# A change to a kernel

A Trainium2 kernel in raw Bass. Each change is traced through the code before it is run; then its result is given, and at the end why.

## The inputs

From the reference program:

~~~python
D_MODEL = 1024
BATCH = 1
SEQ = 1024
DEPTH = 2
DEC_BATCH = 8
DEC_SEQ = 1
PAST_LEN = 8192
PAGE_SIZE = 128
N_EVEN = (DEPTH + 1) // 2
N_ODD = DEPTH // 2
D_MIX = D_MODEL
D_HALF = D_MIX // 2
H_A = 4
DV_A = D_HALF // H_A
DK_A = DV_A // 2
GLA_RANK = 16
GLA_TAU = 16.0
H_B = 4
DV_B = D_HALF // H_B
DK_B = DV_B // 2
ROPE_BASE = 10000.0
H_C = 4
DK_C = D_HALF // H_C
DV_C = D_HALF // H_C
D_RG = D_HALF
RG_BLOCKS = 8
RG_BW = D_RG // RG_BLOCKS
RG_C = 8.0
CONV_W = 4
D_FF = (8 * D_MODEL + 3 * 256 - 1) // (3 * 256) * 256
CHUNK = 64
EPS = 1e-6
EVEN_SIZES = (H_A * DK_A, H_A * DK_A, H_A * DV_A, D_HALF, GLA_RANK,
              H_B * DK_B, H_B * DK_B, H_B * DV_B, D_HALF)
ODD_SIZES = (H_C * DK_C, H_C * DK_C, H_C * DV_C, H_C, H_C, H_C * DV_C, D_RG, D_RG)
D_IN_EVEN = sum(EVEN_SIZES)
D_IN_ODD = sum(ODD_SIZES)
kernel_name = "hybrid_gla_retnet_mlstm_rglru_step"
~~~

The reference program's inputs, by name, type and shape:

~~~text
x_prompt: float32 [1, 1024, 1024]
x_sample: float32 [8, 1, 1024]
state_gla: float32 [1, 8, 4, 64, 128]
state_ret: float32 [1, 8, 4, 64, 128]
state_mlstm_C: float32 [1, 8, 4, 128, 128]
state_mlstm_n: float32 [1, 8, 4, 128]
state_mlstm_m: float32 [1, 8, 4]
state_rglru_h: float32 [1, 8, 512]
state_rglru_conv: float32 [1, 8, 3, 512]
norm_mix: float32 [2, 1024]
norm_ffn: float32 [2, 1024]
norm_final: float32 [1024]
even_w_in: float32 [1, 1024, 3088]
even_w_lr: float32 [1, 16, 256]
even_b_lr: float32 [1, 256]
even_gn_gla: float32 [1, 512]
even_gn_ret: float32 [1, 512]
even_w_out: float32 [1, 1024, 1024]
odd_w_in: float32 [1, 1024, 3080]
ml_b_i: float32 [1, 4]
ml_b_f: float32 [1, 4]
odd_gn_ml: float32 [1, 512]
rg_conv_w: float32 [1, 4, 512]
rg_conv_b: float32 [1, 512]
rg_w_r: float32 [1, 8, 64, 64]
rg_b_r: float32 [1, 512]
rg_w_i: float32 [1, 8, 64, 64]
rg_b_i: float32 [1, 512]
rg_lam: float32 [1, 512]
odd_w_out: float32 [1, 1024, 1024]
ffn_w_up: float32 [2, 1024, 5632]
ffn_w_down: float32 [2, 2816, 1024]
~~~

## The kernel

This version passes the check below. Parts that the changes do not touch are left out, as marked.

~~~python
from contextlib import ExitStack
import numpy as np
import concourse.bass as bass
from concourse import mybir
F32 = mybir.dt.float32
F32R = mybir.dt.float32r
ALU = mybir.AluOpType
ACT = mybir.ActivationFunctionType
P = 128
D = 1024
KT = D // P
TP = 1024
NS = 8
NT = TP + NS
DFF = 2816
NF = DFF // P
NG = NF // 2
EPS = 1e-6
TAU = 16.0
HD = 128
DK = 64
# ... lines 22 to 25 left out
A, B = 0, 1
W = (512, 520)
C = 128
NC = 4
R0, R1, REF = 31, 95, 63
B_IN, B_OUT, B_FFN = 0, 24, 32
NB = B_FFN + 3 * NF
PC = {}
def _columns():
    at = 0
# ... lines 36 to 39 left out
        at += n
    return at
# ... lines 42 to 55 stand in the diff
                    add(("nrv", N_FFN[L, X]))
                add(("up", L, X, g, q))
                if q % 2:
                    add(("hh", L, X, g, q // 2))
                if q == 2:
                    add(("hl", L, X, g, 0))
                for s in at.get((g, q), ()):
# ... lines 63 to 71 stand in the diff
                        for s in at.get((g, 4), ()):
# ... lines 73 to 103 stand in the diff
            for ph in range(3):
                g, q = places[ph]
                at.setdefault((g + places[3][c], q), []).append((kind, X, c, ph))
        at.setdefault((places[0][0] + places[3][NC], places[0][1]), []).append((kind, X, NC, 0))
        return at
    def out(L, X, n, after):
        for m in range(KT):
            add(("out", L, X, m))
            if m:
                add(("xs", n, m - 1))
            for s in after.get(m, ()):
                add(s)
        add(("xs", n, KT - 1))
    def merge(*ds):
        at = {}
        for d in ds:
            for k, v in d.items():
                at.setdefault(k, []).extend(v)
        return at
    def mix(L, X):
        return [("mx", L, X, h) for h in range(8)]
# ... lines 125 to 166 left out
    at = {}
# ... lines 168 to 199 left out
        at = {}
# ... lines 201 to 207 left out
    def rows(X):
        return {(0, 0): [("r1", X, 0)], (0, 1): [("r1", X, 1)], (0, 2): [("r1", X, 2)], (1, 0): [("p1", X)]}
    projections(A, 4, recurrent(A))
    ffn(0, B, 5, merge(rows(A), scan("s1", A, ((0, 2), (0, 4), (1, 1), (1, 2, 4, 6, 8))),
                       {(9, 0): mix(1, A)[0:2], (9, 1): mix(1, A)[2:4], (9, 2): mix(1, A)[4:6], (9, 3): mix(1, A)[6:8]}))
    out(1, A, 6, {2: [("nrm", 5), ("nrv", 5)]})
# ... lines 214 to 227 stand in the diff
        it = order()
        self.u, self.bank, self.free, self.ev, self.evac = {}, {}, {}, {}, {}
        self.blocks, self.blk = [], {}
        used = [None] * 4
        count = {"D": 0, "A": 0}
        cur = 0
        n_units = 0
        src_first, src_end = [], []
        down = {}
        self.rs_end = {}
        rs_cur = {A: 0, B: 0}
        for x in it:
# ... lines 240 to 254 stand in the diff
            cur += nb
            self.u[x] = u
            self.bank[u] = b
            before = {"D": 0, "A": 0}
            for n in range(b, b + nb):
                if used[n] is not None:
                    e, c = self.ev[used[n]]
# ... lines 262 to 267 stand in the diff
            self.evac[x] = count[e]
            if k in ("sm", "in", "up"):
                rs_cur[X] = count[e]
            new = []
            if k == "sm":
                new = [("sm", x[1])]
            elif k == "in":
                new = [NB * x[1] + x[3]]
            elif k == "out":
                new = [NB * x[1] + B_OUT + x[3]]
# ... lines 278 to 292 stand in the diff
                    at = NB * x[1] + B_FFN + (8 + g * 6 if g < NG - 1 else 4 + (NG - 1) * 6)
                    new = [at, at + 1]
# ... lines 295 to 305 left out
        self.end = src_end
        self.n_units = n_units
        after = {}
# ... lines 309 to 318 left out
        assert sum(1 for x in out if x[0] == "w") == len(self.blocks)
    def done(self, x):
        return self.u[x] + 1
def build(nc, a, o):
    pl = Plan()
    ctx = ExitStack()
    with ctx:
        top = [nc.sbuf_base + (-nc.sbuf_base) % 64]
        def at(name, shape, dt, offset):
            return nc.alloc_sbuf_tensor_at(name, shape, dt, offset=offset, align_bytes=16)
# ... lines 329 to 335 left out
        U = KT * W[B] * 4
        RB = W[B] * 4
        rP, rQ, rSA, rSB = region(2 * U), region(2 * U), region(3 * U), region(3 * U)
        wreg = region(4 * 8192)
        wh = [at(f"wh{s}", [P, D], F32R, wreg + 8192 * s) for s in range(4)]
        wl = [at(f"wl{s}", [P, D], F32R, wreg + 8192 * s + 4096) for s in range(4)]
        wr = [at(f"wr{s}", [P, D], F32, wreg + 8192 * s + 4096) for s in range(4)]
        cc, par = sb("cc", NCC), sb("par", NPC)
        rs = [sb("rsA", W[A]), sb("rsB", W[B])]
# ... lines 345 to 347 left out
        S, Cn = at("S", [P, 512], F32, sreg), at("Cn", [P, 516], F32, sreg)
        mreg = region(4 * 180)
        kreg = region(4 * 40)
        xhA, xlA = at("xh0", [P, KT * W[A]], F32R, rP), at("xl0", [P, KT * W[A]], F32R, rP + U)
        xhB0, xlB0 = at("xh1", [P, KT * W[B]], F32R, rQ), at("xl1", [P, KT * W[B]], F32R, rQ + U)
# ... lines 353 to 358 stand in the diff
        hidh = at("hidh", [P, 4 * W[B]], F32R, rQ)
        hidl = at("hidl", [P, 4 * W[B]], F32R, rQ + 4 * RB)
        hf = at("hf", [P, 4 * W[B]], F32, rQ + 4 * RB)
# ... lines 362 to 364 left out
        for (L, X), b in sbase.items():
# ... lines 366 to 385 left out
        GS = tw("GS", 512, 27136)
# ... lines 387 to 392 left out
        vb = at("vb", [P, 8], F32, mreg + 688)
# ... lines 394 to 429 left out
        ps = ctx.enter_context(nc.psum_tensor("ps", [P, 8, 512], F32))
        def sem(name):
            return ctx.enter_context(nc.semaphore(name))
        s_w = [sem(f"w{s}") for s in range(4)]
        x_in = [sem(f"x_in{m}") for m in range(KT)]
        s_rsw = [sem(f"rsw{n}") for n in range(2)]
        s_prep = [sem(f"prep{X}") for X in (A, B)]
        s_ret = [sem(f"ret{X}") for X in (A, B)]
        s_rgc = [sem(f"rgc{X}") for X in (A, B)]
        (s_const, s_par, s_warm, s_smp, s_smp1, s_odd, s_st0, s_ss0, s_st1, s_ss1, s_rgo, s_y) = (sem(n) for n in (
# ... lines 440 to 445 stand in the diff
            "si", "sr", "hh", "hl", "ga", "mh", "ml", "fin"))
        (s_lf, s_ln, s_lg, s_fx, s_cos, s_rot, s_glr) = (sem(n) for n in ("lf", "ln", "lg", "fx", "cos", "rot", "glr"))
        (s_sc, s_tr, s_kt, s_o, s_kv, s_p, s_m, s_on, s_st, s_var, s_e, s_tok, s_std, s_qk, s_F) = (sem(n) for n in (
            "sc", "tr", "kt", "o", "kv", "p", "m", "on", "st", "var", "e", "tok", "std", "qk", "F"))
        (s_qt, s_pk, s_km, s_kvs, s_sf, s_sn, s_qo, s_q1, s_qm, s_q2, s_qm2, s_q3, s_q4, s_qx) = (sem(n) for n in (
            "qt", "pk", "km", "kvs", "sf", "sn", "qo", "q1", "qm", "q2", "qm2", "q3", "q4", "qx"))
        (s_ra, s_rb, s_rp, s_rc, s_re, s_pt, s_pa, s_pw) = (sem(n) for n in (
            "ra", "rb", "rp", "rc", "re", "pt", "pa", "pw"))
        (s_bc, s_ty, s_kt1, s_in, s_o1, s_ar, s_my, s_pp, s_y1, s_v1, s_d, s_tk1, s_it, s_s1) = (sem(n) for n in (
            "bc", "ty", "kt1", "in", "o1", "ar", "my", "pp", "y1", "v1", "d", "tk1", "it", "s1"))
        (s_xc, s_lam, s_lam2, s_th, s_rat, s_rsq, s_ru) = (sem(n) for n in ("xc", "lam", "lam2", "th", "rat", "rsq", "ru"))
# ... lines 457 to 465 stand in the diff
            return t[:, j * W[X]:(j + 1) * W[X]]
        def cut(ap, X):
            return ap if X == A else ap.rearrange("p (c w) -> p c w", c=2)
        def bank(b, X, first=0, end=P):
# ... lines 470 to 472 left out
        def heads(t, X, first, n, lo, hi, e=slice(0, P)):
# ... lines 474 to 481 left out
        def source_ready(eng, n, m):
            X = NORMS[n][0]
# ... lines 484 to 492 stand in the diff
            return 16 if L == 0 else 36
        def side_by_side(s):
# ... lines 495 to 503 left out
        def _(sp):
# ... lines 505 to 522 left out
            def transfer(name, m=None):
# ... lines 524 to 584 left out
                elif name == "smp1out":
                    sp.wait_ge(s_sn1, NS)
                    sp.dma_start(o["ss_odd"].rearrange("b p n -> p b n"),
# ... lines 588 to 593 stand in the diff
                    sp.wait_ge(s_unit, pl.done(("out", 0, A, KT - 1)))
                sp.wait_ge(s_evd, pl.evac["in", 0, X, j])
# ... lines 596 to 599 left out
            def final(m):
                sp.wait_ge(s_fin, m + 2)
                src = x[A][:].rearrange("p (m t) -> p m t", m=KT)
                sp.dma_start(o["yT"][:, m:m + 2, 0:W[A]], src[:, m:m + 2, :]).then_inc(s_y, 16)
            def final_half(c):
                src = x[B][:].rearrange("p (m t) -> p m t", m=KT)
                for m in range(0, KT, 2):
                    sp.wait_ge(s_fin, KT * (1 + c) + m + 2)
                    sp.dma_start(o["yT"][:, m:m + 2, 512 + 260 * c:772 + 260 * c],
                                 src[:, m:m + 2, 260 * c:260 * c + 260]).then_inc(s_y, 16)
            for k, *v in pl.items:
                if k == "w":
                    weights(v[0])
                elif k == "dma":
# ... lines 614 to 619 stand in the diff
                    final_half(v[0])
            sp.wait_ge(s_st0, 16)
            sp.wait_ge(s_ss0, 16)
            sp.wait_ge(s_st1, 32)
            sp.wait_ge(s_ss1, 48)
# ... lines 625 to 627 left out
        def _(pe):
            started = set()
            def banks_free(u):
                ge(pe, s_evd, pl.free[u]["D"])
                ge(pe, s_eva, pl.free[u]["A"])
            def weights_ready(u):
                for n in pl.blk[u]:
                    pe.wait_ge(s_hi, n + 1)
                    if n < 3:
                        pe.wait_ge(s_lod, n + 1)
                    else:
                        pe.wait_ge(s_lo, n - 2)
# ... lines 640 to 648 stand in the diff
                s, b = pl.blk[u][0] % 4, pl.bank[u]
                sh, sl = src
# ... lines 651 to 685 left out
            def on_x(u, X, n, cols):
                fresh = None
                if n not in started:
                    started.add(n)
                    fresh = lambda k: x_tile_ready(n, k)
                dense(u, X, cols, split_of(n), fresh)
            def on_mix(u, L, X):
# ... lines 693 to 728 stand in the diff
                pe.wait_ge(s_acce, 6)
                pe.matmul(ps[:, 6, 0:260], ones, rs[B][:, 0:260], start=True, stop=False)
# ... lines 731 to 926 left out
            for it in pl.items:
                k, *v = it
                u = pl.u.get(it)
                if it == ("sm", 0, A):
# ... lines 931 to 936 stand in the diff
                    norm_half_first()
                elif k == "nx":
# ... lines 939 to 983 left out
        def _(act):
            def weights_hi(n):
                w = block_cols(n)
                act.wait_ge(s_w[n % 4], 16 * (n // 4 + 1))
                raw, hi = wr[n % 4][:, 0:w], wh[n % 4][:, 0:w]
                if w == KT * 16:
                    raw, hi, _ = side_by_side(n % 4)
                act.activation(hi, raw, ACT.Copy).then_inc(s_hi, 1)
# ... lines 992 to 1002 stand in the diff
                ge(act, s_acc, KT * (n - 1) + m - 1)
                act.activation(sq[m % 2][:, 0:W[X]], src, ACT.Square).then_inc(s_sq, 1)
            def x_first(m):
                act.wait_ge(x_in[m], 16)
                act.activation(tile(xhA, m, A), tile(xraw[A], m, A), ACT.Copy, scale=pcol("gmix0", m)).then_inc(s_xh, 1)
# ... lines 1008 to 1010 left out
            def half_square(c, m):
# ... lines 1012 to 1014 left out
                act.wait_ge(s_evd, pl.evac["dh", c, B, m])
                if c and m > 5:
                    act.wait_ge(s_nrme, 1)
# ... lines 1018 to 1023 stand in the diff
                if c == 0:
                    act.activation(rs[B][:, e], ps[:, 6, 0:260], ACT.Sqrt, bias=pcol("eps"), scale=1.0 / D).then_inc(s_rse, 1)
# ... lines 1026 to 1083 left out
            def mix_hi(L, X, h):
# ... lines 1085 to 1094 left out
                dst, src = tile(mixh[L, X], h, X), tile(vm[L, X], h, X)
                if L == 0 or h < 4:
                    act.activation(dst, src, ACT.Copy, scale=pcol(f"gn{L}", h)).then_inc(s_mh, 1)
                else:
                    act.activation(dst, src, ACT.Copy).then_inc(s_mh, 1)
            def hidden_gate(it, X, q):
                act.wait_ge(s_evd, pl.evac[it])
# ... lines 1102 to 1108 stand in the diff
                if i == 0:
                    act.wait_ge(s_ra, X + 1)
                    act.activation(BB[X][0:4, 0:W[X]], BB[X][0:4, 0:W[X]], ACT.Exp, scale=-1.0)
                    act.drain()
                    act.activation(BB[X][0:4, 0:W[X]], BB[X][0:4, 0:W[X]], ACT.Ln, bias=1.0).then_inc(s_rb, 1)
                elif i == 2 and X == B:
                    act.wait_ge(s_rc, 2)
                    act.activation(rsm[0:4, :], rsm[0:4, :], ACT.Exp).then_inc(s_re, 1)
            def mlstm_columns(X):
                act.wait_ge(s_pt, X + 1)
                src = ps[:, 4, :].rearrange("p (c r) -> p c r", c=NC)
# ... lines 1120 to 1174 left out
            for it in pl.items:
                k, *v = it
                if k == "w":
                    weights_hi(v[0])
                elif k == "x0":
# ... lines 1180 to 1185 stand in the diff
                    norm_half(v[0])
                elif k == "xs":
# ... lines 1188 to 1225 left out
        def _(pool):
            def weights_lo(n):
# ... lines 1228 to 1232 left out
                if w == KT * 16:
                    raw, hi, lo = side_by_side(n % 4)
                pool.tensor_tensor(lo, raw, hi.bitcast(F32), ALU.subtract).then_inc(s_lo, 1)
            def x_squares(n, m):
# ... lines 1237 to 1240 left out
                if m == 0:
                    ge(pool, s_evd, pl.rs_end[n])
# ... lines 1243 to 1248 stand in the diff
                    return
# ... lines 1250 to 1256 stand in the diff
            def rotate(X, q):
                j = (2, 3, 6, 7)[q]
                pool.wait_ge(s_prep[X], 64)
                pool.wait_ge(s_evd, pl.evac["in", 0, X, j])
# ... lines 1261 to 1331 left out
            def rows(X):
                pool.wait_ge(s_ra, X + 1)
                pool.memset(RW[X][:], 0.0)
                pool.tensor_copy(h3(sel[X][0:4, :]), bcast(ident[0:4, 0:4], P))
                pool.memset(vt[X][:].rearrange("p (h n) -> p h n", h=4)[:, :, HD:HD + 1], 1.0)
                pool.drain()
                pool.sem_inc(s_rp, 1)
# ... lines 1339 to 1355 left out
            for k, *v in pl.items:
                if k == "w":
# ... lines 1358 to 1363 stand in the diff
                    rotate(*v)
                elif k == "s0i":
# ... lines 1366 to 1382 left out
        def _(v):
            def by_rs(it, dst, X, scale=None):
                u = pl.u[it]
                v.wait_ge(s_unit, u + 1)
                src = bank(pl.bank[u], X)
                if scale is None:
                    mm = v.tensor_tensor(cut(dst, X), src, cut(rs[X][:], X), ALU.mult)
                else:
                    mm = v.scalar_tensor_tensor(cut(dst, X), src, scale, cut(rs[X][:], X), ALU.mult, ALU.mult)
# ... lines 1392 to 1398 stand in the diff
                if n == 1:
# ... lines 1400 to 1405 stand in the diff
                raw, hi, lo = wr[n][:, 0:w], wh[n][:, 0:w], wl[n][:, 0:w]
                if w == KT * 16:
                    raw, hi, lo = side_by_side(n)
                v.tensor_tensor(lo, raw, hi.bitcast(F32), ALU.subtract).then_inc(s_lod, 1)
# ... lines 1410 to 1562 left out
            def gla_sample_end(i):
# ... lines 1564 to 1572 left out
                else:
# ... lines 1574 to 1578 left out
                    v.tensor_tensor(osb[:], osb[:], ors[:], ALU.mult)
                    v.drain()
# ... lines 1581 to 1588 stand in the diff
                else:
                    v.tensor_tensor(lo, src, hi, ALU.subtract).then_inc(s_ml, 1)
            def accumulate(it, L, X, m):
# ... lines 1592 to 1594 left out
                v.wait_ge(s_unit, u + 1)
                t = cut(tile(x[X], m, X), X)
                v.tensor_tensor(t, bank(pl.bank[u], X), t, ALU.add).then_inc(s_evd, 1)
            def up(it, L, X, g, q, n):
                if q % 2 == 0:
# ... lines 1600 to 1605 stand in the diff
                    v.wait_ge(s_sr, n)
                    v.wait_ge(s_unit, u + 1)
                    t = (2 * (g % 2) + q // 2) * W[X]
                    v.tensor_tensor(cut(hf[:, t:t + W[X]], X), bank(pl.bank[u], X), cut(sq[q // 2][:, 0:W[X]], X),
                                    ALU.mult).then_inc(s_evd, 1)
# ... lines 1611 to 1614 left out
            def rows(X, i):
# ... lines 1616 to 1875 left out
            for it in pl.items:
# ... lines 1877 to 1879 left out
                elif k == "x0":
# ... lines 1881 to 1886 stand in the diff
                    norm_half_first()
# ... lines 1888 to 1966 left out
    half = DK // 2
# ... lines 1968 to 1980 left out
    blocks, small = [], []
    for L in range(2):
# ... lines 1983 to 2000 left out
        up, dn = i["ffn_w_up"][L], i["ffn_w_down"][L]
# ... lines 2002 to 2015 left out
    for L in range(2):
# ... lines 2017 to 2081 left out
    return tuple(np.ascontiguousarray(x) for x in out)
~~~

## The check

Each version is built for the chip and then run in the instruction-level simulator with its race detector on. The run must end, and the outputs must be finite and agree with the reference within bounds. A version can fail by a data race, a semaphore race, a deadlock, NaN or inf, wrong values, a read of memory that it has not written, or a refusal by the build. The simulator fills memory that was never written with NaN and refuses most reads of bytes that still belong to an earlier tile. The race detector takes semaphore waits and drains, with what follows from them, as order. Queue order serves between TensorE's matmuls and transposes, except in the row-tile case below; on another engine it does not order a compute instruction's write after an earlier compute instruction's read, whatever the distance. It also counts as data races, when nothing orders them, two engines on one PSUM bank and 32-partition quadrant, reads included; two matmuls from different row tiles of one tiling mode into one bank and quadrant; and two Pool instructions in which different Q7 cores both read or both write the same 16 partitions, the cores being counted from each operand's start partition. A wait on an engine's compute instruction covers its earlier compute instructions. Most reads of SBUF or PSUM bytes last written under another tensor's name are refused, padding included.

## Change 1, to the kernel above

~~~diff
--- before.py
+++ after.py
@@ -42,14 +42,18 @@
 NPC = _columns()
 CC_ID, CC_ONE, CC_MASK, NCC = 0, 128, 256, 384
 NORMS = ((A, "gmix0"), (B, "gmix0"), (A, "gffn0"), (A, "gmix1"), (B, "gffn0"), (B, "gmix1"), (A, "gffn1"),
-         (A, None), (B, "gffn1"), (B, None))
+         (B, "gffn1"), (A, None), (B, None))
+LAST = 7
 IN1 = (12, 13, 14, 15, 20, 21, 22, 23, 0, 1, 2, 3, 4, 5, 6, 7, 8, 9, 10, 11, 16, 17, 18, 19)
 N_IN = {(0, A): 0, (0, B): 1, (1, A): 3, (1, B): 5}
-N_FFN = {(0, A): 2, (0, B): 4, (1, A): 6, (1, B): 8}
+N_FFN = {(0, A): 2, (0, B): 4, (1, A): 6, (1, B): 7}
+PIECE = (0, 1, 4, 5, 6, 7, 3)
+PSTEP = (0, 0, 1, 1, 2, 2, 3)
+PAIRS = ((0, 2), (4, 6), (6, 8), (3, 4))
 def order():
     it = []
     add = it.append
-    def ffn(L, X, n_next, at, halves=False):
+    def ffn(L, X, n_next, at):
         for g in range(NG):
             for q in range(4):
                 if g == 0 and q == 0 and (L, X) in ((0, A), (1, B)):
@@ -63,9 +67,13 @@
                     add(s)
                 if g == 0 and q == 0 and (L, X) in ((0, A), (1, B)):
                     add(("nrm", N_FFN[L, X]))
+            for s in at.get((g, "end"), ()):
+                add(s)
             if g:
                 for m in range(KT):
                     add(("down", L, X, g - 1, m))
+                    for s in at.get((g, "down", m), ()):
+                        add(s)
                     if m == 1:
                         add(("hl", L, X, g, 1))
                     if m == 3:
@@ -73,31 +81,53 @@
                             add(s)
             else:
                 add(("hl", L, X, g, 1))
-        if halves:
-            for c in range(2):
-                for m in range(KT):
-                    add(("dh", c, X, m))
-                    if m:
-                        add(("xe", c, m - 1))
-                    if c and m == 2:
-                        add(("ne", 0))
-                    if c and m == 4:
-                        add(("nr",))
-                    if c and m == 6:
-                        add(("nx", 4))
-                add(("xe", c, KT - 1))
-            add(("nx", 5))
-            add(("nx", 6))
-            add(("nx", 7))
-            add(("fe", 0))
-            add(("ne", 1))
-            add(("fe", 1))
-            return
         for m in range(KT):
             add(("down", L, X, NG - 1, m))
-            if m:
+            for s in at.get((NG, "down", m), ()):
+                add(s)
+            if m and n_next:
                 add(("xs", n_next, m - 1))
-        add(("xs", n_next, KT - 1))
+        if n_next:
+            add(("xs", n_next, KT - 1))
+    def last_ffn(at):
+        for f in range(NF):
+            g, kk = f // 2, f % 2
+            for i in range(7):
+                add(("sp", f, i))
+                if i == 1 and f and (kk or f == 2):
+                    add(("hl", 1, B, (f - 1) // 2, (f - 1) % 2))
+                for s in at.get((f, i), ()):
+                    add(s)
+            add(("hh", 1, B, g, kk))
+            if f + 2 < NF:
+                add(("wq", f + 2))
+            if kk and g:
+                for m in range(KT):
+                    add(("down", 1, B, g - 1, m))
+                    if m == 1:
+                        add(("hl", 1, B, g, 1))
+                    for s in at.get((f, "down", m), ()):
+                        add(s)
+                if g + 1 < NG:
+                    add(("wd", g + 1))
+        for c in range(2):
+            for m in range(KT):
+                add(("dh", c, B, m))
+                if m:
+                    add(("xe", c, m - 1))
+                if c and m == 2:
+                    add(("ne", 0))
+                if c and m == 4:
+                    add(("nr",))
+                if c and m == 6:
+                    add(("nx", 4))
+            add(("xe", c, KT - 1))
+        add(("nx", 5))
+        add(("nx", 6))
+        add(("nx", 7))
+        add(("fe", 0))
+        add(("ne", 1))
+        add(("fe", 1))
     def scan(kind, X, places):
         at = {}
         for c in range(NC):
@@ -214,14 +244,57 @@
     projections(B, 6, merge({1: [("dma", "rgB")]}, recurrent(B)))
     add(("dma", "oddB"))
     add(("dma", "rgout"))
-    ffn(1, A, 7, merge(rows(B), scan("s1", B, ((0, 2), (0, 4), (1, 0), (1, 2, 3, 4, 5))),
-                       {(6, 1): [("dma", "smp1")], (6, 2): [("u0",)], (7, 0): [("u1",)]},
-                       {p: [("us", 2 * i), ("us", 2 * i + 1)] for i, p in enumerate(((7, 2), (7, 4), (8, 1), (8, 3)))},
-                       {(8, 4): [("ue", 0), ("dma", "smp1out")], (9, 0): [("ue", 1)], (9, 2): mix(1, B)[0:2],
-                        (9, 3): mix(1, B)[2:4], (9, 4): mix(1, B)[4:6], (10, 0): mix(1, B)[6:8]}))
-    out(1, B, 8, {2: [("nrm", 7), ("nrv", 7)], 3: [("fin", 0), ("fin", 1)], 4: [("fo", 0), ("fin", 2), ("fin", 3)],
-                  5: [("fo", 2), ("fin", 4), ("fin", 5)], 6: [("fo", 4), ("fin", 6), ("fin", 7)], 7: [("fo", 6)]})
-    ffn(1, B, 9, {}, halves=True)
+    outs = []
+    for m in range(KT):
+        outs.append(("out", 1, B, m))
+        if m:
+            outs.append(("xs", LAST, m - 1))
+    outs += [("xs", LAST, KT - 1), ("wd", 0), ("lnw",)]
+    ffn(1, A, None, merge(rows(B), scan("s1", B, ((0, 2), (0, 4), (1, 0), (1, 2, 3, 4, 5))),
+                          {(6, 1): [("dma", "smp1")], (6, 2): [("u0",)], (7, 0): [("u1",)]},
+                          {p: [("us", 2 * i), ("us", 2 * i + 1)] for i, p in enumerate(((7, 2), (7, 4), (8, 1), (8, 3)))},
+                          {(8, 2): mix(1, B)[4:6], (8, 4): [("ue", 0), ("dma", "smp1out")], (9, 0): [("ue", 1)] + mix(1, B)[6:8],
+                           (9, 1): mix(1, B)[0:2], (9, 2): mix(1, B)[2:4], (9, "end"): outs,
+                           (9, "down", 2): [("nrm", LAST)], (9, "down", 3): [("nrv", LAST)],
+                           (9, "down", 6): [("xn", 0)], (9, "down", 7): [("xn", 1)],
+                           (10, 0): [("xn", 2), ("xn", 3), ("xh", 0)], (10, 1): [("xn", 4), ("xn", 5)],
+                           (10, 2): [("xn", 6), ("xn", 7), ("xh", 1)], (10, 3): [("xt", 0), ("xt", 1)], (10, "end"): [("wq", 0)],
+                           (10, "down", 1): [("xh", 3), ("xh", 2)], (10, "down", 3): [("xt", 2), ("xl", 0)],
+                           (10, "down", 4): [("xh", 4), ("xl", 1)], (10, "down", 5): [("xh", 5), ("wS", 0)],
+                           (10, "down", 6): [("wH", 0, 0), ("xl", 2), ("xh", 6)],
+                           (10, "down", 7): [("wq", 1), ("wH", 0, 1), ("xl", 3)], (NG, "down", 0): [("wH", 0, 2), ("xl", 4)],
+                           (NG, "down", 1): [("wH", 0, 3), ("xl", 5)], (NG, "down", 2): [("xl", 6)],
+                           (NG, "down", 5): [("wS", 1)]}))
+    at = {(0, i): [("wH", 1, i - 1)] for i in (1, 2, 3, 4)}
+    for f in range(2, NF):
+        if f == 2 or f % 2 == 0:
+            at.setdefault((f - 1, 3), []).append(("wS", f))
+            for j, i in enumerate((4, 5, 6)):
+                at.setdefault((f - 1, i), []).append(("wH", f, j))
+            at.setdefault((f, 0), []).append(("wH", f, 3))
+        elif f == 3:
+            at.setdefault((2, 3), []).append(("wS", f))
+            for j, i in enumerate((4, 5, 6)):
+                at.setdefault((2, i), []).append(("wH", f, j))
+            at.setdefault((3, 0), []).append(("wH", f, 3))
+        else:
+            at.setdefault((f - 2, "down", 3), []).append(("wS", f))
+            for j, m in enumerate((4, 5, 6, 7)):
+                at.setdefault((f - 2, "down", m), []).append(("wH", f, j))
+    at.setdefault((0, 5), []).append(("wD", 0, 0))
+    at.setdefault((0, 6), []).append(("wD", 0, 1))
+    for g in range(1, NG):
+        f = 2 * g + 2 if g + 1 < NG else 2 * g + 1
+        at.setdefault((f, 3) if g + 1 < NG else (f, 1), []).append(("wD", g, 0))
+        at.setdefault((f, 5) if g + 1 < NG else (f, 2), []).append(("wD", g, 1))
+    for m in range(KT):
+        at.setdefault((4 + m, 2), []).append(("xs", 8, m))
+    at.setdefault((12, 4), []).extend([("nrm", 8), ("nrv", 8)])
+    for m in range(0, KT, 2):
+        at.setdefault((14 + m // 2, 1), []).append(("fin", m))
+        at.setdefault((14 + m // 2, 4), []).append(("fin", m + 1))
+        at.setdefault((14 + m // 2, 6), []).append(("fo", m))
+    last_ffn(at)
     return it
 class Plan:
     def __init__(self):
@@ -240,15 +313,14 @@
             k = x[0]
             if k == "xs" and x[2] == 0:
                 self.rs_end[x[1]] = rs_cur[NORMS[x[1]][0]]
-            if k not in ("sm", "in", "z", "out", "up", "down", "dh", "rg", "s1"):
+            if k not in ("sm", "in", "z", "out", "up", "down", "dh", "rg", "s1", "sp"):
                 continue
             if k == "s1" and not (x[3] == 2):
                 continue
             u = n_units
             n_units += 1
-            X = {"sm": 2, "in": 2, "z": 1, "out": 2, "up": 2, "down": 2, "dh": 2, "rg": 1, "s1": 1}[k]
-            X = x[X]
-            nb = 1 if k == "dh" else 2 if X == B or k == "s1" else 1
+            X = B if k == "sp" else x[{"sm": 2, "in": 2, "z": 1, "out": 2, "up": 2, "down": 2, "dh": 2, "rg": 1, "s1": 1}[k]]
+            nb = 1 if k in ("dh", "sp") else 2 if X == B or k == "s1" else 1
             if nb == 2 and cur % 2:
                 cur += 1
             b = cur % 4
@@ -262,6 +334,17 @@
                     before[e] = max(before[e], c)
                 used[n] = u
             self.free[u] = before
+            if k == "sp":
+                i = x[2]
+                if i == 0:
+                    count["A"] += 1
+                    self.ev[u] = ("A", count["A"])
+                else:
+                    self.ev[u] = ("D", count["D"] + (0, 1, 2, 5, 3, 4, 6)[i])
+                    if i == 6:
+                        count["D"] += 6
+                self.evac[x] = self.ev[u][1]
+                continue
             e = "A" if k == "rg" else "D"
             count[e] += 1
             self.ev[u] = (e, count[e])
@@ -278,15 +361,8 @@
             elif k == "up":
                 g, q = x[3], x[4]
                 new = [NB * x[1] + B_FFN + (0 if g == 0 else 4 + (g - 1) * 6) + q]
-            elif k == "dh":
-                g = NG - 1
-                if x[1:] == (0, B, 0):
-                    new = [NB + B_FFN + 4 + g * 6, NB + B_FFN + 5 + g * 6]
-                    down["dh"] = [len(self.blocks), len(self.blocks) + 1]
-                else:
-                    for n in down["dh"]:
-                        src_end[n] = u
-                    self.blk[u] = down["dh"]
+            elif k == "dh" or k == "down" and x[1:3] == (1, B):
+                continue
             elif k == "down":
                 g = x[3]
                 if x[4] == 0:
@@ -353,6 +429,27 @@
         xhB, xlB = at("xh2", [P, KT * W[B]], F32R, rSA + U), at("xl2", [P, KT * W[B]], F32R, rSA + 2 * U)
         xraw = [at("xr0", [P, KT * W[A]], F32, rSB), at("xr1", [P, KT * W[B]], F32, rQ + U)]
         x = [at("xA", [P, KT * W[A]], F32, rQ + U), at("xB", [P, KT * W[B]], F32, rSA)]
+        Q = W[B] // 2
+        qat = [rSA + U + 4 * KT // 2 * Q * n for n in range(8)] + [rSB + 2 * U + 4 * KT // 2 * Q * n for n in range(4)]
+        qat += [rSB + 4 * KT // 2 * Q * n for n in range(2)]
+        xq = at("xq", [P, 4 * KT // 2 * Q], F32, qat[0])
+        lo_at = (qat[0], qat[2], qat[4], qat[1], qat[3], qat[5], qat[6])
+        hi_at = tuple(qat[7:14])
+        xqr = [xq[:, n * KT // 2 * Q:(n + 1) * KT // 2 * Q] if n < 4 else at(f"xqr{i}", [P, KT // 2 * Q], F32, lo_at[i])[:]
+               for i, n in enumerate((0, 2, 4, 1, 3, 5, 6))]
+        xql = [at(f"xql{i}", [P, KT // 2 * Q], F32R, lo_at[i]) for i in range(7)]
+        xqh = [at(f"xqh{i}", [P, KT // 2 * Q], F32R, hi_at[i]) for i in range(7)]
+        wset = ((rP, rP + 16384), (wreg + 16384, wreg))
+        wqr = [at(f"wqr{s}", [P, 4096], F32, wset[s][0]) for s in range(2)]
+        wql = [at(f"wql{s}", [P, 4096], F32R, wset[s][0]) for s in range(2)]
+        wqh = [at(f"wqh{s}", [P, 4096], F32R, wset[s][1]) for s in range(2)]
+        dbase = rSB + 2 * 4 * KT // 2 * Q
+        dwh = [at(f"dwh{s}", [P, D], F32R, dbase + 8192 * s) for s in range(2)]
+        dwl = [at(f"dwl{s}", [P, D], F32R, dbase + 8192 * s + 4096) for s in range(2)]
+        dwr = [at(f"dwr{s}", [P, D], F32, dbase + 8192 * s + 4096) for s in range(2)]
+        gsum = at("gsum", [P, W[B]], F32, dbase + 16384)
+        p1, usum = at("p1", [P, Q], F32, dbase + 16384 + RB), at("usum", [P, Q], F32, dbase + 16384 + RB + 4 * Q)
+        assert dbase + 16384 + 2 * RB <= rSB + 2 * U
         def split_of(n):
             X = NORMS[n][0]
             return (xhA, xlA) if X == A else (xhB0, xlB0) if n == 1 else (xhB, xlB)
@@ -440,6 +537,10 @@
             "const", "par", "warm", "smp", "smp1_in", "odd", "st0", "ss0", "st1", "ss1", "rgo", "yout"))
         (s_hi, s_lo, s_unit, s_evd, s_eva, s_xh, s_xl, s_sq, s_acc, s_nrm, s_nq) = (sem(n) for n in (
             "whi", "wlo", "unit", "evd", "eva", "xh", "xl", "sq", "acc", "nrm", "nq"))
+        s_wq = [sem(f"wq{s}") for s in range(2)]
+        s_wd = [sem(f"wd{s}") for s in range(2)]
+        (s_wsum, s_qhi, s_qlo, s_dhi, s_dlo, s_xn, s_xqh, s_xql, s_gsi, s_hm) = (sem(n) for n in (
+            "wsum", "qhi", "qlo", "dhi", "dlo", "xn", "xqh", "xql", "gsi", "hm"))
         (s_lod, s_sq0, s_acc0, s_sqe, s_acce, s_nrme, s_rse) = (sem(n) for n in (
             "wlod", "sq0", "acc0", "sqe", "acce", "nrme", "rse"))
         (s_si, s_sr, s_hh, s_hl, s_ga, s_mh, s_ml, s_fin) = (sem(n) for n in (
@@ -457,9 +558,13 @@
         (s_u1, s_u2, s_u3, s_u4, s_u5, s_u6, s_u7, s_u8, s_uo, s_pk1, s_km1, s_kv1, s_sf1, s_sn1, s_ux) = (sem(n) for n in (
             "u1", "u2", "u3", "u4", "u5", "u6", "u7", "u8", "uo", "pk1", "km1", "kv1", "sf1", "sn1", "ux"))
         ident, ones, mask = (cc[:, n:n + 128] for n in (CC_ID, CC_ONE, CC_MASK))
-        XI = {0: 0, 1: 1, 2: 2, 3: 3, 4: 4, 5: 5, 6: 6, 8: 7}
+        XI = {0: 0, 1: 1, 2: 2, 3: 3, 4: 4, 5: 5, 6: 6}
+        XH = (0, 1, 3, 2, 4, 5, 6)
+        XQ = tuple(XH.index(i) for i in range(7))
         FI = {(0, A): 0, (0, B): 1, (1, A): 2, (1, B): 3}
         MI = {(0, A): 0, (0, B): 8, (1, A): 16, (1, B): 24}
+        def mixed(L, X, h):
+            return MI[L, X] + ((h + 4) % 8 if (L, X) == (1, B) else h) + 1
         def pcol(name, j=0, p=P):
             return par[0:p, PC[name] + j:PC[name] + j + 1]
         def tile(t, j, X):
@@ -484,9 +589,8 @@
             if n < 2:
                 eng.wait_ge(x_in[m], 16 * (n + 1))
                 return tile(xraw[X], m, X)
-            unit = {2: ("out", 0, A, m), 4: ("out", 0, B, m), 6: ("out", 1, A, m), 8: ("out", 1, B, m),
-                    3: ("down", 0, A, NG - 1, m), 5: ("down", 0, B, NG - 1, m), 7: ("down", 1, A, NG - 1, m),
-                    9: ("down", 1, B, NG - 1, m)}[n]
+            unit = {2: ("out", 0, A, m), 4: ("out", 0, B, m), 6: ("out", 1, A, m), 7: ("out", 1, B, m),
+                    3: ("down", 0, A, NG - 1, m), 5: ("down", 0, B, NG - 1, m), 8: ("down", 1, A, NG - 1, m)}[n]
             eng.wait_ge(s_evd, pl.evac[unit])
             return tile(x[X], m, X)
         def small_cols(L):
@@ -588,6 +692,24 @@
                                  Cs[:].rearrange("p (b n) -> p b n", b=NS)).then_inc(s_ss1, 16)
                     sp.dma_start(o["n_s"], nin[:]).then_inc(s_ss1, 16)
                     sp.dma_start(o["m_all"], ms[0:4, 0:9]).then_inc(s_ss1, 16)
+            def weight_set(f):
+                if f == 0:
+                    sp.wait_ge(s_unit, pl.done(("up", 1, A, NG - 1, 3)))
+                elif f == 1:
+                    sp.wait_ge(s_unit, pl.done(("down", 1, A, NG - 2, KT - 1)))
+                else:
+                    sp.wait_ge(s_unit, pl.done(("sp", f - 2, 6)))
+                b = NB + B_FFN + (2 * f if f < 2 else 4 + (f // 2 - 1) * 6 + 2 * (f % 2))
+                for i in range(2):
+                    sp.dma_start(wqr[f % 2][:, i * D:(i + 1) * D], a["wblk"][b + i]).then_inc(s_wq[f % 2], 16)
+            def down_blocks(g):
+                if g == 0:
+                    sp.wait_ge(s_unit, pl.done(("out", 1, B, KT - 1)))
+                else:
+                    sp.wait_ge(s_unit, pl.done(("down", 1, B, g - 1, KT - 1)))
+                b = NB + B_FFN + (8 + g * 6 if g < NG - 1 else 4 + (NG - 1) * 6)
+                for i in range(2):
+                    sp.dma_start(dwr[i][:], a["wblk"][b + i]).then_inc(s_wd[i], 16)
             def swapped(X, q):
                 j = (2, 3, 6, 7)[q]
                 if X == B:
@@ -614,6 +736,10 @@
                     transfer(*v)
                 elif k == "rs":
                     swapped(*v)
+                elif k == "wq":
+                    weight_set(v[0])
+                elif k == "wd":
+                    down_blocks(v[0])
                 elif k == "fo":
                     final(v[0])
                 elif k == "fe":
@@ -640,9 +766,9 @@
             def x_tile_ready(n, k):
                 pe.wait_ge(s_xh, KT * XI[n] + k + 1)
                 pe.wait_ge(s_xl, KT * XI[n] + k + 1)
-            def mix_tile_ready(n, k):
-                pe.wait_ge(s_mh, n + k + 1)
-                pe.wait_ge(s_ml, n + k + 1)
+            def mix_tile_ready(L, X, k):
+                pe.wait_ge(s_mh, mixed(L, X, k))
+                pe.wait_ge(s_ml, mixed(L, X, k))
             def dense(u, X, cols, src, ready):
                 weights_ready(u)
                 banks_free(u)
@@ -693,36 +819,61 @@
                 fresh = None
                 if (L, X) not in started:
                     started.add((L, X))
-                    fresh = lambda k: mix_tile_ready(MI[L, X], k)
+                    fresh = lambda k: mix_tile_ready(L, X, k)
                 dense(u, X, P, (mixh[L, X], mixl[L, X]), fresh)
+            def product(u, f, i):
+                pe.wait_ge(s_qhi, 4 * f + PSTEP[i] + 1)
+                pe.wait_ge(s_qlo, 4 * f + PSTEP[i] + 1)
+                if f == 0:
+                    pe.wait_ge(s_xqh, XQ[i] + 1)
+                    pe.wait_ge(s_xql, i + 1)
+                banks_free(u)
+                b = pl.bank[u]
+                for k in range(KT // 2):
+                    w, e = slice(PIECE[i] * 512 + k * P, PIECE[i] * 512 + (k + 1) * P), slice(k * Q, (k + 1) * Q)
+                    for wt, xt, first, end in ((wqh[f % 2], xqh[i], k == 0, False), (wqh[f % 2], xql[i], False, False),
+                                               (wql[f % 2], xqh[i], False, k == KT // 2 - 1)):
+                        mm = pe.matmul(ps[:, b, 0:Q], wt[:, w], xt[:, e], start=first, stop=end)
+                mm.then_inc(s_unit, 1)
+            def down_weights(u, L, X, g, k):
+                if (L, X) == (1, B):
+                    return dwh[k], dwl[k]
+                s = pl.blk[u][k] % 4
+                return wh[s], wl[s]
+            def down_ready(u, L, X, g):
+                if (L, X) == (1, B):
+                    pe.wait_ge(s_dhi, 2 * g + 2)
+                    pe.wait_ge(s_dlo, 2 * g + 2)
+                else:
+                    weights_ready(u)
+                pe.wait_ge(s_hh, FI[L, X] * NF + 2 * g + 2)
+                pe.wait_ge(s_hl, FI[L, X] * NF + 2 * g + 2)
             def down(u, L, X, g, m):
                 if m == 0:
-                    weights_ready(u)
-                    pe.wait_ge(s_hh, FI[L, X] * NF + 2 * g + 2)
-                    pe.wait_ge(s_hl, FI[L, X] * NF + 2 * g + 2)
+                    down_ready(u, L, X, g)
                 banks_free(u)
                 b = pl.bank[u]
                 for k in range(2):
-                    s, w = pl.blk[u][k] % 4, slice(m * P, (m + 1) * P)
+                    hi, lo_ = down_weights(u, L, X, g, k)
+                    w = slice(m * P, (m + 1) * P)
                     t = (2 * (g % 2) + k) * W[X]
-                    for wt, xt, first, end in ((wh[s], hidh, k == 0, False), (wh[s], hidl, False, False),
-                                               (wl[s], hidh, False, k == 1)):
+                    for wt, xt, first, end in ((hi, hidh, k == 0, False), (hi, hidl, False, False),
+                                               (lo_, hidh, False, k == 1)):
                         for c, lo, n in pieces(X):
                             mm = pe.matmul(ps[:, b + c, 0:n], wt[:, w], xt[:, t + lo:t + lo + n], start=first, stop=end)
                 mm.then_inc(s_unit, 1)
             def down_half(u, c, m):
                 g = NG - 1
                 if (c, m) == (0, 0):
-                    weights_ready(u)
-                    pe.wait_ge(s_hh, FI[1, B] * NF + 2 * g + 2)
-                    pe.wait_ge(s_hl, FI[1, B] * NF + 2 * g + 2)
+                    down_ready(u, 1, B, g)
                 banks_free(u)
                 b = pl.bank[u]
                 for k in range(2):
-                    s, w = pl.blk[u][k] % 4, slice(m * P, (m + 1) * P)
+                    hi, lo_ = down_weights(u, 1, B, g, k)
+                    w = slice(m * P, (m + 1) * P)
                     t = (2 * (g % 2) + k) * W[B] + 260 * c
-                    for wt, xt, first, end in ((wh[s], hidh, k == 0, False), (wh[s], hidl, False, False),
-                                               (wl[s], hidh, False, k == 1)):
+                    for wt, xt, first, end in ((hi, hidh, k == 0, False), (hi, hidl, False, False),
+                                               (lo_, hidh, False, k == 1)):
                         mm = pe.matmul(ps[:, b, 0:260], wt[:, w], xt[:, t:t + 260], start=first, stop=end)
                 mm.then_inc(s_unit, 1)
             def norm_half_first():
@@ -931,6 +1082,8 @@
                     first_units(u)
                 elif it == ("in", 0, A, 0):
                     pass
+                elif k == "sp":
+                    product(u, *v)
                 elif k == "dh":
                     down_half(u, v[0], v[2])
                 elif it == ("ne", 0):
@@ -992,11 +1145,9 @@
             def x_split(n, m):
                 X, g = NORMS[n]
                 src = source_ready(act, n, m)
-                if g:
+                if g and n != LAST:
                     if n == 4:
                         act.wait_ge(s_ss0, 16)
-                    if n == 8:
-                        act.wait_ge(s_ss1, 48)
                     act.activation(tile(split_of(n)[0], m, X), src, ACT.Copy, scale=pcol(g, m)).then_inc(s_xh, 1)
                 if n == 1:
                     act.wait_ge(s_acc0, KT)
@@ -1018,6 +1169,29 @@
                 elif m > 1:
                     act.wait_ge(s_acce, 6 * c + m - 1)
                 act.activation(half_of(c, m), tile(x[B], m, B)[:, e], ACT.Square).then_inc(s_sqe, 1)
+            def quarter_hi(i):
+                act.wait_ge(s_xn, (1, 2, 4, 3, 2, 3, 5)[i])
+                act.activation(xqh[i][:], xqr[i], ACT.Copy).then_inc(s_xqh, 1)
+            def set_hi(f, j):
+                if j in (0, 3):
+                    act.wait_ge(s_wq[f % 2], 32 * (f // 2 + 1))
+                else:
+                    act.wait_ge(s_wsum, f + 1)
+                if (f, j) == (1, 0):
+                    act.wait_ge(s_unit, pl.done(("down", 1, A, NG - 1, KT - 1)))
+                e = slice(512 * PAIRS[j][0], 512 * PAIRS[j][1])
+                act.activation(wqh[f % 2][:, e], wqr[f % 2][:, e], ACT.Copy).then_inc(s_qhi, 1)
+            def down_hi(g, k):
+                act.wait_ge(s_wd[k], 16 * (g + 1))
+                act.activation(dwh[k][:], dwr[k][:], ACT.Copy).then_inc(s_dhi, 1)
+            def first_product(it, f, i):
+                act.wait_ge(s_unit, pl.u[it] + 1)
+                if f:
+                    act.wait_ge(s_evd, pl.evac["sp", f - 1, 4])
+                act.activation(p1[:], ps[:, pl.bank[pl.u[it]], 0:Q], ACT.Copy).then_inc(s_eva, 1)
+            def gate_sum(f):
+                act.wait_ge(s_evd, pl.evac["sp", f, 4])
+                act.activation(gsum[:], gsum[:], ACT.Silu).then_inc(s_gsi, 1)
             def norm_half(c):
                 e = slice(260 * c, 260 * c + 260)
                 act.wait_ge(s_nrme, c + 1)
@@ -1102,7 +1276,10 @@
                 t = sq[q // 2][:, 0:W[X]]
                 act.activation(t, t, ACT.Silu).then_inc(s_si, 1)
             def hidden_hi(L, X, g, k):
-                act.wait_ge(s_evd, pl.evac["up", L, X, g, 2 * k + 1])
+                if (L, X) == (1, B):
+                    act.wait_ge(s_hm, 2 * g + k + 1)
+                else:
+                    act.wait_ge(s_evd, pl.evac["up", L, X, g, 2 * k + 1])
                 t = slice((2 * (g % 2) + k) * W[X], (2 * (g % 2) + k + 1) * W[X])
                 act.activation(hidh[:, t], hf[:, t], ACT.Copy).then_inc(s_hh, 1)
             def rows(X, i):
@@ -1180,6 +1357,18 @@
                     x_first(v[0])
                 elif k == "q0x":
                     x_first_square(v[0])
+                elif k == "lnw":
+                    act.activation(vb[:, 0:1], pcol("eps"), ACT.Ln)
+                elif k == "xh":
+                    quarter_hi(v[0])
+                elif k == "wH":
+                    set_hi(*v)
+                elif k == "wD":
+                    down_hi(*v)
+                elif k == "sp" and v[1] == 0:
+                    first_product(it, *v)
+                elif k == "sp" and v[1] == 4:
+                    gate_sum(v[0])
                 elif k == "xe":
                     half_square(*v)
                 elif k == "ne":
@@ -1243,6 +1432,18 @@
                     pool.tensor_copy(rs[X][:], t).then_inc(s_acc, 1)
                 else:
                     pool.tensor_tensor(rs[X][:], rs[X][:], t, ALU.add).then_inc(s_acc, 1)
+            def set_lo(f, j):
+                pool.wait_ge(s_qhi, 4 * f + j + 1)
+                pool.wait_ge(s_wsum, f + 1)
+                for n in range(*PAIRS[j]):
+                    e = slice(512 * n, 512 * n + 512)
+                    last = pool.tensor_tensor(wql[f % 2][:, e], wqr[f % 2][:, e], wqh[f % 2][:, e].bitcast(F32), ALU.subtract)
+                last.then_inc(s_qlo, 1)
+            def down_lo(g, k):
+                pool.wait_ge(s_dhi, 2 * g + k + 1)
+                for e in (slice(0, 512), slice(512, 1024)):
+                    last = pool.tensor_tensor(dwl[k][:, e], dwr[k][:, e], dwh[k][:, e].bitcast(F32), ALU.subtract)
+                last.then_inc(s_dlo, 1)
             def half_squares(c, m):
                 e = slice(260 * c, 260 * c + 260)
                 if m > (3 if c else 5):
@@ -1250,7 +1451,7 @@
                 pool.drain()
                 pool.wait_ge(s_sqe, KT * c + m + 1)
                 if m == 0:
-                    pool.wait_ge(s_evd, pl.evac["up", 1, B, NG - 1, 2])
+                    pool.wait_ge(s_xn, 2)
                     pool.tensor_copy(rs[B][:, e], half_of(c, 0)).then_inc(s_acce, 1)
                 else:
                     pool.tensor_tensor(rs[B][:, e], rs[B][:, e], half_of(c, m), ALU.add).then_inc(s_acce, 1)
@@ -1358,6 +1559,10 @@
                     weights_lo(v[0])
                 elif k == "xs":
                     x_squares(*v)
+                elif k == "wH":
+                    set_lo(*v)
+                elif k == "wD":
+                    down_lo(*v)
                 elif k == "xe":
                     half_squares(*v)
                 elif k == "rot":
@@ -1392,7 +1597,7 @@
                 mm.then_inc(s_evd, 1)
             def x_split(n, m):
                 X, g = NORMS[n]
-                if not g:
+                if not g or n == LAST:
                     return
                 src = source_ready(v, n, m)
                 v.wait_ge(s_xh, KT * XI[n] + m + 1)
@@ -1400,6 +1605,65 @@
                     v.wait_ge(s_sq, m + 1)
                 v.scalar_tensor_tensor(tile(split_of(n)[1], m, X), src, pcol(g, m),
                                        tile(split_of(n)[0], m, X).bitcast(F32), ALU.mult, ALU.subtract).then_inc(s_xl, 1)
+            def scaled(m):
+                kh, k = m // 4, m % 4
+                half = KT // 2 * Q
+                dst = xq[:, 2 * half * kh:2 * half * (kh + 1)].rearrange("p (t c) -> p t c", t=2)[:, :, k * Q:(k + 1) * Q]
+                mm = v.scalar_tensor_tensor(dst, cut(tile(x[B], m, B), B), pcol("gffn1", m), cut(rs[B][:], B), ALU.mult, ALU.mult)
+                if k == 3:
+                    mm.then_inc(s_xn, 1)
+            def quarter_sum(i):
+                v.drain()
+                b11, b12, b21, b22 = xqr[0], xqr[3], xqr[1], xqr[4]
+                if i == 0:
+                    v.tensor_tensor(xqr[5], b22, b12, ALU.subtract)
+                    v.drain()
+                    v.tensor_tensor(b12, b12, b11, ALU.subtract).then_inc(s_xn, 1)
+                elif i == 1:
+                    v.tensor_tensor(xqr[2], b22, xqr[3], ALU.subtract).then_inc(s_xn, 1)
+                else:
+                    v.tensor_tensor(xqr[6], xqr[2], b21, ALU.subtract).then_inc(s_xn, 1)
+            def quarter_lo(i):
+                v.drain()
+                v.wait_ge(s_xqh, XQ[i] + 1)
+                v.tensor_tensor(xql[i][:], xqr[i], xqh[i][:].bitcast(F32), ALU.subtract).then_inc(s_xql, 1)
+            def set_sums(f):
+                a11, a12, a21, a22, s2, s1, s4, s3 = (wqr[f % 2][:, 512 * n:512 * n + 512] for n in range(8))
+                v.drain()
+                v.wait_ge(s_wq[f % 2], 32 * (f // 2 + 1))
+                v.tensor_tensor(s1, a21, a22, ALU.add)
+                v.tensor_tensor(s3, a11, a21, ALU.subtract)
+                v.drain()
+                v.tensor_tensor(s2, s1, a11, ALU.subtract)
+                v.drain()
+                v.tensor_tensor(s4, a12, s2, ALU.subtract).then_inc(s_wsum, 1)
+            def products_sum(it, f, i):
+                if i == 0:
+                    return
+                u = pl.u[it]
+                src = ps[:, pl.bank[u], 0:Q]
+                t = (2 * (f // 2 % 2) + f % 2) * W[B]
+                v.drain()
+                if i == 1:
+                    v.wait_ge(s_eva, pl.evac["sp", f, 0])
+                v.wait_ge(s_unit, u + 1)
+                if i == 1:
+                    v.tensor_tensor(gsum[:, 0:Q], src, p1[:], ALU.add).then_inc(s_evd, 1)
+                elif i == 2:
+                    v.tensor_tensor(usum[:], src, p1[:], ALU.add).then_inc(s_evd, 1)
+                elif i == 3:
+                    v.tensor_tensor(p1[:], src, usum[:], ALU.add)
+                elif i == 4:
+                    v.tensor_tensor(gsum[:, Q:2 * Q], src, p1[:], ALU.add).then_inc(s_evd, 1)
+                elif i == 5:
+                    v.tensor_tensor(usum[:], src, usum[:], ALU.add).then_inc(s_evd, 1)
+                    v.drain()
+                    v.tensor_tensor(hf[:, t + Q:t + 2 * Q], ps[:, pl.bank[pl.u["sp", f, 3]], 0:Q], usum[:], ALU.add).then_inc(s_evd, 1)
+                else:
+                    v.tensor_tensor(hf[:, t:t + Q], usum[:], src, ALU.subtract).then_inc(s_evd, 1)
+                    v.drain()
+                    v.wait_ge(s_gsi, f + 1)
+                    v.tensor_tensor(hf[:, t:t + 2 * Q], hf[:, t:t + 2 * Q], gsum[:], ALU.mult).then_inc(s_hm, 1)
             def weights_lo(n):
                 w = block_cols(n)
                 v.wait_ge(s_hi, n + 1)
@@ -1581,8 +1845,7 @@
                     v.tensor_tensor(heads(vm[0, B], B, 0, 8, 512, 520), osb[:].rearrange("p (b h) -> p h b", b=NS),
                                     heads(gt[0, B], B, 0, 8, 512, 520), ALU.mult).then_inc(s_qx, 1)
             def mix_lo(L, X, h):
-                n = MI[L, X] + h + 1
-                v.wait_ge(s_mh, n)
+                v.wait_ge(s_mh, mixed(L, X, h))
                 src, hi, lo = tile(vm[L, X], h, X), tile(mixh[L, X], h, X).bitcast(F32), tile(mixl[L, X], h, X)
                 if L == 0 or h < 4:
                     v.scalar_tensor_tensor(lo, src, pcol(f"gn{L}", h), hi, ALU.mult, ALU.subtract).then_inc(s_ml, 1)
@@ -1600,6 +1863,8 @@
                     v.drain()
                     if (L, X, g, q) == (1, A, 0, 0):
                         v.wait_ge(s_rgo, 64)
+                    if (L, X, g, q) == (1, A, NG - 1, 0):
+                        v.wait_ge(s_acc, KT * LAST)
                     by_rs(it, sq[q // 2][:, 0:W[X]], X)
                 else:
                     u = pl.u[it]
@@ -1881,6 +2146,16 @@
                     x_first(z[0])
                 elif k == "q0x":
                     x_first_square(z[0])
+                elif k == "xn":
+                    scaled(z[0])
+                elif k == "xt":
+                    quarter_sum(z[0])
+                elif k == "xl":
+                    quarter_lo(z[0])
+                elif k == "wS":
+                    set_sums(z[0])
+                elif k == "sp":
+                    products_sum(it, *z)
                 elif k == "dh":
                     accumulate_half(it, z[0], z[2])
                 elif k == "nr":
~~~

### Trace

1. The hunks, in order.
 - Constants: NORMS is reordered and LAST=7, N_FFN, PIECE, PSTEP and PAIRS are set.
 - order(): `ffn` gains "end" and "down" hooks, and `last_ffn` issues items sp, wq, wd, wD, wS and wH.
 - Tail of order(): out(1,B) moves inside ffn(1,A) at (9,"end"), and hooks for xn, xt, xh and xl are added.
 - Plan: "sp" units use one bank each, with custom evacuation counts.
 - build: buffers xq, xql, xqh, wqr/wql/wqh, dwr/dwl/dwh, gsum, p1 and usum over rSA, rSB, rP and wreg.
 - Semaphores: wq, wd, wsum, qhi, qlo, dhi, dlo, xn, xqh, xql, gsi, hm.
 - SP: weight_set and down_blocks. PE: product and down_ready. ACT: hi parts, first_product and gate_sum, with the s_ss1 wait removed. Pool: set_lo, down_lo and a new first wait in half_squares. Vector: scaled, quarter_sum, quarter_lo, set_sums and products_sum.

2. Space. A quarter is 4*8//2*260 = 4160 bytes, and U = 16640. qat[0..7] fills rSA+U to rSA+3U exactly, qat[8..11] fills rSB+2U to rSB+3U, and qat[12..13] is the first 8320 bytes of rSB. dbase is rSB+8320, and the tail ends at 8320+16384+4160 = 28864, below 33280. wset[0] takes 32768 of rP's 33280. No overlap appears here.

3. Is the seven-product algebra right? The pieces are a11, a12, a21, a22, s2, s1, s4, s3. The products are P1=a11·b11, P2=a12·b21, s2·T2, s1·T1, s4·b22, s3·T3, a22·T4. `xqr[3]` becomes b12-b11, `xqr[2]` is b22-T1, `xqr[5]` is b22-b12 and `xqr[6]` is T2-b21. The sums are C11=P1+P2, C12=(P1+s2T2+s1T1)+s4b22, C22=usum+s1T1 and C21=usum-a22T4, as the Winograd form requires.

4. Do the sp evacuation counts match the increments? The vector increments are 1 at i=1, 2 at i=2, none at i=3, 3 at i=4, 4 then 5 at i=5, and 6 at i=6. The table (0,1,2,5,3,4,6) says the same, with i=3's bank released at 5. Banks go c, c+1, c+2, c+3, c, c+1, c+2, and, where no down units come between, the next f's i=0 takes c+3, already due at 5. No conflict.

5. p1: ACT writes it for f after `act.wait_ge(s_evd, pl.evac["sp", f - 1, 4])`, which follows the vector engine's last read at i=4. Vector i=1 waits for s_eva. In between, v.drain() orders the vector's own uses.

6. xn values: scaled(3) gives 1, scaled(7) gives 2, xt 0 gives 3, xt 1 gives 4 and xt 2 gives 5. The waits (1,2,4,3,2,3,5) fit. The ACT order of xh is 0,1,3,2,4,5,6 and equals XH. xt 2 reads b21 before xl 1 overwrites it.

7. sq buffers: up(1,A,10,0) waits `s_acc` ≥ KT*LAST = 56. Norm 7 ends at KT*6+8 = 56, so the buffers are free.

8. Weight sets. The old-path blocks are 4 small (assuming one per sm unit), 96 in, 32 out, 132 up and 66 down, 330 in all. The last two then sit in slots 0 and 1, and down group 9 in slots 2 and 3. wqr[1] covers slots 2 and 3 after down(9) is done. wqh[1] covers slots 0 and 1 after `pl.done(("down", 1, A, NG - 1, KT - 1))`. For f≥2 the DMA waits for sp(f-2,6), and set_hi and set_sums wait for 32*(f//2+1). Both transfers share the semaphore, but only the full 32 is awaited. Holds.

9. The removed `act.wait_ge(s_ss1, 48)`. It stood before norm 8 wrote xhB at rSA+U. The new writer of that range is scaled(), and no printed line makes it wait for s_ss1, though smp1out may still be reading Cs or nin. Where Cs and nin live is left out, so a race here is possible but not shown.

10. Down weights: which wd items exist? `outs` adds ("wd", 0). In last_ffn, under `if kk and g:`, stands `add(("wd", g + 1))`. The first trip with kk=1 and g≥1 is f=3, g=1: it adds down(1,B,0,·) and then ("wd", 2). f=5 adds wd 3, and so on; f=19, g=9 adds wd 10; f=21 adds none. At f=1, g=0 and the branch is skipped. The items are therefore 0, 2, 3, ..., 10, and ("wd", 1) is never issued. The other printed hooks hold only wD, not wd.

11. Does anything else supply the second increment? s_wd[k] rises only in down_blocks. wd 0 brings it to 16. down_hi(1,k), placed at (4,3) and (4,5), waits `s_wd[k], 16 * (g + 1)` = 32. The next transfer is wd 2, and SP first executes `sp.wait_ge(s_unit, pl.done(("down", 1, B, g - 1, KT - 1)))` with g=2, that is, down(1,B,1,7) done.

12. Close the loop. down(1,B,1,0) on PE calls down_ready, which waits s_dhi ≥ 4. s_dhi stands at 2 after group 0 and needs down_hi(1,0) and (1,1). ACT waits for s_wd=32, SP waits for down(1,B,1,7), and PE waits for ACT. ACT stops at item (4,3), before gate_sum(4), so the vector engine halts at `v.wait_ge(s_gsi, f + 1)` with f=4. SP is also held in front of wq 6.

13. Could PE pass down group 1 by another route? The unit is f=5's ("down", 1, B, 1, m), and `if m == 0: down_ready(...)` is unconditional. The cycle stands on every schedule.

14. A second place, group 10: wD(10,0) is placed at (21,1), before down(1,B,9,·). Its DMA waits for down(1,B,9,7). ACT would block ahead of gate_sum(21), the vector engine would block on s_gsi, and PE would run out of banks by the fifth down unit. That is a further hang, met later.

15. Hidden slots: f=4 reuses group 0's columns after down(0) at f=3, ordered by s_unit of sp(4,5). No fault.

16. Weighing. The missing wd 1 is certain and stops SP, ACT, PE and vector in the last FFN near f=4. The s_ss1 overlap would come earlier, but rests on an unseen address. The forecast is a hang.

Verdict before the run: it deadlocks (chance of passing: 3 in 100).

### Result

The version failed with a data race.

~~~text
RaceCondition: Single-core race (core 0)
READ(wqh0_101) without proper synchronization with prior op WRITE(wqh0_101) which is Activation instruction #971, but this READ is only synchronized with Activation instructions through #970.
Prior Instruction I-20131 : ACT Activation wait:S[wq0]>=96 out=[dt.float32r@wqh0_101_set+1536:[[4096, 128], [1, 512]]] in=[dt.float32@wqr0_97_set+1536:[[4096, 128], [1, 512]], 0, 1, 0] func=ActivationFunctionType.Copy  update:S[qhi]++1
Current Instruction I-15345 :  PE Matmult wait:S[evd]>=574 out=[dt.float32@ps_set+1024:[[4096, 128], [1, 260]]] in=[dt.float32r@xqh6_96_set:[[1040, 128], [1, 260]], dt.float32r@wqh0_101_set+1536:[[4096, 128], [1, 128]]] start_tensor_calc=True stop_tensor_calc=False tile_size=(128, 128) tile_position=(0, 0) 
~~~

## Trying a fix

The ACT write waits `S[wq0]>=96` and fills columns 1536 to 2047: `set_hi(4, 3)`. The PE read with `xqh6` is product (4,6), waiting for `s_qhi` 4*4+3+1 = 20. `at.setdefault((f, 0), [])` puts `wH(4,3)` into f=4, after the four `wH(5,j)` at (3,"down",4..7). Increment 20 is therefore `wH(5,0)`; `wH(4,3)` is 24. Every even f from 4 repeats this. The counts need wH in order of f: (f-1,6) precedes those downs, and `wq(f)` needs only `sp(f-2,6)`. Hidden behind the race stand steps 10 and 14: `wd 1` is never issued, and `wD(10,k)` precedes the downs its load awaits. So `wd g` must follow down g-1, and `wD(10,k)` must move into f=21's downs.

~~~diff
--- before.py
+++ after.py
@@ -109,6 +109,5 @@
                     for s in at.get((f, "down", m), ()):
                         add(s)
-                if g + 1 < NG:
-                    add(("wd", g + 1))
+                add(("wd", g))
         for c in range(2):
             for m in range(KT):
@@ -272,5 +271,5 @@
             for j, i in enumerate((4, 5, 6)):
                 at.setdefault((f - 1, i), []).append(("wH", f, j))
-            at.setdefault((f, 0), []).append(("wH", f, 3))
+            at.setdefault((f - 1, 6), []).append(("wH", f, 3))
         elif f == 3:
             at.setdefault((2, 3), []).append(("wS", f))
@@ -286,6 +285,6 @@
     for g in range(1, NG):
         f = 2 * g + 2 if g + 1 < NG else 2 * g + 1
-        at.setdefault((f, 3) if g + 1 < NG else (f, 1), []).append(("wD", g, 0))
-        at.setdefault((f, 5) if g + 1 < NG else (f, 2), []).append(("wD", g, 1))
+        at.setdefault((f, 3) if g + 1 < NG else (f, "down", 6), []).append(("wD", g, 0))
+        at.setdefault((f, 5) if g + 1 < NG else (f, "down", 7), []).append(("wD", g, 1))
     for m in range(KT):
         at.setdefault((4 + m, 2), []).append(("xs", 8, m))
~~~

ACT and Pool now meet wH in order of f, so count 4*f+j+1 names part j of set f. Loads 0 to 10 are all issued, each after the previous group's downs and before its `wD`. At f=21 ACT waits only for downs that PE and the vector engine finish without it. The unseen lines of the tail, `half_of` among them, may still hide a race with the new buffers; a pass is likelier than not. Chance of passing: 72 in 100.

The patched version passed the check.

The pass bears out the count fault: `s_qhi` and `s_qlo` now rise in order of f and j. This cures it and gives up no part of the change. The group loads rest on the code alone, since no run showed the hang or tested the hunks apart; nothing was run on a chip. "before its `wD`" is false as item order for load 10: `add(("wd", g))` stands after f=21's downs, and the `s_wd` wait orders it.

## Why change 1 failed

The deciding rule comes from the code and the message: a wait for a count by itself covers a compute write only if the increment of that write, of a later compute instruction or drain of its engine, or of an instruction issued after a wait or drain that covers it, is among the first that many. Before the change these weights went through `weights_ready`, whose `s_hi` count follows the block number. The engines run independently, and the Trainium skill's overview calls unsynced access to one memory a real hazard, so a chip could multiply stale weights (not run).

The trace in hindsight. Step 8 went wrong. It closed weight sets with "Holds" after checking DMA waits and overlap, and did not count `s_qhi` or `s_qlo` against `pe.wait_ge(s_qhi, 4 * f + PSTEP[i] + 1)`. Listing the hooks of two neighbouring sets would have shown the crossing.

Steps 10 to 13 found a second fault that the code supports, the missing `("wd", 1)`. It would be a hang, but no run shows it. `product(4, 6)` needs nothing past ACT's stop at (4,3), so the race is met first. In the patched version both that cycle and step 14's are gone. Step 14's "by the fifth down unit" is loose: a B `down` unit takes two of the four banks, so PE would stop at the third. Step 16 weighed the hang and an unproven `s_ss1` overlap, and left the count fault out.

To carry over. When a wait computes a cumulative count from indices, as with `4 * f + PSTEP[i] + 1`, write out the producer's real issue order across neighbouring iterations, hooks included, and confirm that the intended write is among the increments that the count covers.
